# Transformer layer: two modulated feed-forward blocks around a gated mixer

A Trainium2 kernel in Tile, and a series of changes to it. Each change is traced through the code, then its result is given.

The kernel runs a modulated feed-forward block, a mixer and a second feed-forward block over 256 tokens of width 2048, with the residual `x` kept in SBUF. Weights arrive by DMA as fp32, ScalarE and VectorE split them into high and low parts, and `prod` adds three TensorE matmuls per 128-row chunk into a PSUM tile. The first 14 gate and up units of the first block run in `lead`, which walks the 16 chunks in the five `STEPS` and keeps the partial sums of 13 of them in SBUF tiles `part`; the other gate and up units accumulate whole in PSUM. Modulation jobs, transposes and gate rows are interleaved by `fill` and `step`. The framework derives all semaphores from tile accesses, `issue_after` adds order on one engine, and each tag's `bufs` bounds how many tiles are live.

## The inputs

The reference program's inputs, by name, type and shape:

~~~text
x: float32 [1, 256, 2048]
c: float32 [1, 2048]
w_ada: float32 [1, 2048, 18432]
b_ada: float32 [1, 18432]
ffn1_pre_g: float32 [1, 2048]
ffn1_post_g: float32 [1, 2048]
ffn1_w_gate: float32 [1, 2048, 5632]
ffn1_w_up: float32 [1, 2048, 5632]
ffn1_w_down: float32 [1, 5632, 2048]
mix_pre_g: float32 [1, 2048]
mix_post_g: float32 [1, 2048]
w_in: float32 [1, 2048, 7184]
gdn_conv_w: float32 [1, 4, 3072]
gdn_a_log: float32 [1, 8]
gdn_dt_bias: float32 [1, 8]
gdn_norm_g: float32 [1, 128]
w_out: float32 [1, 2048, 2048]
ffn2_pre_g: float32 [1, 2048]
ffn2_post_g: float32 [1, 2048]
ffn2_w_gate: float32 [1, 2048, 5632]
ffn2_w_up: float32 [1, 2048, 5632]
ffn2_w_down: float32 [1, 5632, 2048]
~~~

## The kernel

This version passes the check below. Parts that the changes do not touch are left out, as marked.

~~~python
from contextlib import ExitStack, nullcontext
import numpy as np
import concourse.bass as bass
import concourse.bacc as bacc
import concourse.tile as tile
from concourse import bass_utils, mybir
F32 = mybir.dt.float32
F32R = mybir.dt.float32r
I32 = mybir.dt.int32
BF16 = mybir.dt.bfloat16
AF = mybir.ActivationFunctionType
ALU = mybir.AluOpType
AX = mybir.AxisListType
PSUM = bass.MemoryType.PSUM
P = 128
SEQ = 256
NT = SEQ // P
D = 2048
KC = D // P
NF = 5632 // 512
PARTS = (range(0, 4), range(4, 8), range(8, NF))
W2 = 2 * P
EPS = 1e-6
SCALE = 128.0 ** -0.5
NEG = -1e30
MAGIC1 = float(0x5F3759DF)
MAGIC = float(0x5F3759DF - (3 << 23) - (1 << 31))
LEAD = 14
STEPS = ((0, 2), (2, 5), (5, 8), (8, 12), (12, 16))
DRAIN, EARLY = 2, 1
FILL1, FILL2, FILL3 = 0.56, 0.76, 0.2
RB, WB = 4, 4
NB4, NB2 = 7, 12
WARM, WARM0 = (10, 18), 5
APART = 6
OFF = 16
LAG_G, LAG_ROWS, LAG_SUMS, LAG_TURN = 6, 2, 4, 1
BANKS6 = ["acc"] * 4 + ["mix"] * 2
LEVELS = (2, 4, 8, 16, 32, 64)
C_Z, C_AB, C_MQ, C_MK, C_MV = 3072, 4096, 4112, 5136, 6160
def constants():
    i = np.arange(P)
    f = np.float32
    c = {}
    c["ident"] = np.eye(P)
    c["ones"] = np.ones((P, P))
    c["tri"] = (i[:, None] <= i[None, :])
    c["emask"] = np.where(i[:, None] <= i[None, :], 0.0, NEG)
# ... lines 49 to 58 left out
    for k, v in c.items():
        m = k[0] == "m" or k in ("emask", "smask")
        off[k] = (m, sum(w.shape[1] for w in cols[m]), v.shape[1])
        cols[m].append(v.astype(f))
    full, masks = (np.ascontiguousarray(np.concatenate(w, axis=1)) for w in cols)
    return full, masks.astype(mybir.dt.np(BF16)), off
CONST, MASKS, COFF = constants()
NC = CONST.shape[1]
class Layer:
    def __init__(self, nc, tc, dr):
        self.nc, self.tc, self.dr = nc, tc, dr
        self.jobs, self.credit = [], 0.0
        self.queues = ([], [], [])
        self.done = {}
    def step(self):
        for q in self.queues:
            while q:
                if next(q[0], True):
                    q.pop(0)
                    continue
                break
    def steps_left(self):
        while any(self.queues):
            self.step()
    def split(self, src, hi, lo):
        self.nc.scalar.copy(hi, src)
        return self.nc.vector.tensor_tensor(lo, src, hi.bitcast(F32), op=ALU.subtract)
    def wtile(self, src, extra=()):
        rows, cols = src.shape
        n, h = rows // P, 1024 // cols
        out = []
        for k in range(0, n, h):
            m = min(h, n - k)
            t = self.rawp.tile([P, h, cols], F32, name="raw", tag="raw")[:, :m]
            self.nc.sync.dma_start(t, src[k * P:(k + m) * P].rearrange("(c p) n -> p c n", p=P))
            hi, lo = extra.pop(0)() if extra else (self.wp.tile([P, h, cols], F32R, name="w" + n, tag="w" + n)
                                                   for n in ("hi", "lo"))
            hi, lo = hi[:, :m], lo[:, :m]
            self.low = self.split(t, hi, lo)
            out.append((hi, lo))
            self.fill()
        return lambda c: (out[c // h][0][:, c % h], out[c // h][1][:, c % h])
    def prod(self, out, a, b, first, last):
        mm = self.nc.tensor.matmul
        mm(out, a[0], b[0], start=first, stop=False)
        mm(out, a[0], b[1], start=False, stop=False)
        return mm(out, a[1], b[0], start=False, stop=last)
    def unit(self, acc, rows, src, col, stat, last=1, extra=()):
        rows = list(rows)
        groups = [[r] for r in rows[:-last]] + [rows[-last:]]
        for g in groups:
            ws = [self.wtile(src[r * 512:(r + 1) * 512, col:col + 512], extra) for r in g]
            for t in range(NT):
                s = slice(t * P, (t + 1) * P)
                for r, w in zip(g, ws):
                    for c in range(4):
                        hi, lo = stat(r * 4 + c)
                        self.mm = self.prod(acc[t], (hi[:, s], lo[:, s]), w(c), r == rows[0] and c == 0,
                                            r == rows[-1] and c == 3)
                self.step()
    def bank(self, kind, shape):
        b = self.banks[kind]
        b.append(b.pop(0))
        return self.psum.tile(shape, F32, name=kind, tag=b[-1], bufs=4 if b[-1] == "acc" else 2)
    def new_acc(self, tag=None):
        if tag:
            self.banks["acc"] = [tag] * 2
        return [self.bank("acc", [P, 512]) for _ in range(NT)]
    def h_at(self, k):
        return self.hT[k // 4][0][:, k % 4], self.hT[k // 4][1][:, k % 4]
    def fill(self):
        if self.jobs:
            self.credit += self.rate
            while self.credit >= 1 and self.jobs:
                self.credit -= 1
                self.jobs.pop(0)()
    def after(self, eng):
        done = self.done.pop(eng, None)
        return self.tc.issue_after(done.ins) if done else nullcontext()
    def drain(self):
        while self.jobs:
            self.jobs.pop(0)()
    def ada_piece(self, acc, v, k, h, w, eng):
        n = w.shape[1]
        r, cols = (v * KC + k) * P, slice(h * n, (h + 1) * n)
        eng.dma_start(w, self.dr["w_adaT"][r:r + P, cols])
        self.nc.vector.scalar_tensor_tensor(w, w, 1.0, self.scb[:, cols], op0=ALU.mult, op1=ALU.mult,
                                            accum_out=acc[:, h, k:k + 1])
    def ada_jobs(self, v, ks):
        st, parts = {}, D // self.aw
        def job(k, h):
            def go():
                if (k, h) == (ks[0], 0):
                    st["acc"] = self.sm.tile([P, 2, KC], F32, name="am", tag="am", bufs=1)
                w = self.adap.tile([P, self.aw], F32, name="ada", tag="ada")
                with self.after("dve"), self.tc.issue_after(self.low.ins):
                    self.ada_piece(st["acc"], v, k, h, w, self.nc.gpsimd)
                if (k, h) == (ks[-1], parts - 1):
                    self.fin(v, slice(ks[0], ks[-1] + 1), st["acc"], parts)
            return go
        return [job(k, h) for k in ks for h in range(parts)]
    def k(self, name):
        m, o, n = COFF[name]
        if m:
            return self.masks[:, o:o + n]
        return self.cst[:, o:o + n] if o < W2 else self.mcst[:, o - W2:o - W2 + n]
    def fin(self, v, ks, acc, parts):
        i, m = v // 3, v % 3
        out = (self.sh, self.d, self.gc)[m][i][:, ks]
        at = lambda n: self.bgt[:, n * KC + ks.start:n * KC + ks.stop]
        w = self.nc.vector
        w.tensor_tensor(out, acc[:, 0, ks], at(v), op=ALU.add)
        if parts == 2:
            w.tensor_tensor(out, out, acc[:, 1, ks], op=ALU.add)
        if m == 1:
            w.scalar_tensor_tensor(out, out, 1.0, at(9 + i), op0=ALU.add, op1=ALU.mult)
        if m == 2:
            w.scalar_tensor_tensor(out, out, 1.0 if i == 1 else 0.5, at(12 + i), op0=ALU.mult, op1=ALU.mult)
            if ks.stop == KC:
                self.queues[2].append(self.gate_out(i))
    def gate_out(self, i):
        nc = self.nc
        for _ in range(LAG_ROWS):
            yield
        ps = self.bank("ms", [P, P])[:KC]
        nc.tensor.transpose(ps, self.gc[i], self.k("ident"))
        row = self.tmp.tile([P, P], F32, name="grow", **self.junk)[:KC]
        nc.scalar.copy(row, ps)
        nc.gpsimd.dma_start(self.gd[i].rearrange("o (k p) -> (o k) p", p=P), row)
        yield
    def gate_rows(self, i, n):
        G = self.tmp.tile([P, 512], F32, name="G", **self.gtag)
        self.nc.gpsimd.dma_start(G, self.gd[i][:, n * 512:(n + 1) * 512].broadcast_to([P, 512]))
        return G
    def load_c(self):
        rows = [self.tmp.tile([1, D // 2], F32, name="row", tag="t4", bufs=2) for _ in range(2)]
        for h, row in enumerate(rows):
            self.nc.sync.dma_start(row, self.dr["c"][:, h * D // 2:(h + 1) * D // 2])
        return rows
    def spread_c(self, rows):
        nc = self.nc
        one = self.tmp.tile([1, P], F32, name="one", **self.junk)
        nc.vector.memset(one, 1.0)
        for n in range(4):
            ps = self.bank("acc", [P, 512])
            nc.tensor.matmul(ps, one, rows[n // 2][:, n % 2 * 512:n % 2 * 512 + 512], start=True, stop=True)
            nc.scalar.activation(self.scb[:, n * 512:(n + 1) * 512], ps, AF.Silu)
    def rsqrt(self, out, t, tag):
        v = self.nc.vector
        u = self.sm.tile(list(t.shape), F32, name="rq_u", tag=tag)
        v.tensor_scalar(out.bitcast(I32), t.bitcast(I32), 1, None, op0=ALU.logical_shift_right)
        v.tensor_scalar(out.bitcast(I32), out.bitcast(I32), -1.0, MAGIC, op0=ALU.mult, op1=ALU.add)
        for a2 in (64.0, 16.0, 4.0):
            v.scalar_tensor_tensor(u, out, a2, out, op0=ALU.mult, op1=ALU.mult)
            v.tensor_tensor(u, u, t, op=ALU.mult)
            last = v.scalar_tensor_tensor(out, u, 3.0, out, op0=ALU.subtract, op1=ALU.mult)
        return last
    def rsqrt1(self, out, t, tag):
        v = self.nc.vector
        u, tq = (self.sm.tile([P, 1], F32, name="rq_" + n, tag=tag + n) for n in "uq")
        v.tensor_scalar(out.bitcast(I32), t.bitcast(I32), 1, None, op0=ALU.logical_shift_right)
        v.tensor_scalar(out.bitcast(I32), out.bitcast(I32), -1.0, MAGIC1, op0=ALU.mult, op1=ALU.add)
        v.tensor_scalar(tq, t, -2.0 ** -13, None, op0=ALU.mult)
        for sc, c in ((t, 3.0), (t, 12.0), (tq, -3.0 / 32)):
            v.scalar_tensor_tensor(u, out, sc, out, op0=ALU.mult, op1=ALU.mult)
            last = v.scalar_tensor_tensor(out, u, c, out, op0=ALU.subtract, op1=ALU.mult)
        return last
    def rstd(self, parts, n, tag):
        s, r = (self.sm.tile([P, NT], F32, name=tag + m, tag=tag + m) for m in "sr")
        self.nc.vector.tensor_reduce(s, parts, axis=AX.X, op=ALU.add)
        self.nc.vector.tensor_scalar(s, s, 1.0 / n, EPS, op0=ALU.mult, op1=ALU.add)
        for t in range(NT):
            last = self.rsqrt1(r[:, t:t + 1], s[:, t:t + 1], tag)
        return r, last
    def new_h(self):
        self.hT = [[self.hp.tile([P, 4, SEQ], F32R, name=f"h{p}{g}", tag=f"h{p}{g}") for p in "hl"]
                   for g in range(4)]
    def diag(self, dg, t, s, eng=None):
        if eng:
            return eng.activation(dg[:, t], self.k("ident"), AF.Copy, scale=s[:, t:t + 1])
        return self.nc.vector.tensor_scalar(dg[:, t], self.k("ident"), s[:, t:t + 1], None, op0=ALU.mult)
    def warm(self, i):
        h = self.hT[3][0]
        with self.tc.issue_after(self.mm.ins):
            ps = self.bank("ms", [P, 512])
            for n in range(WARM[i]):
                self.nc.tensor.matmul(ps, h[:, 0, :P], h[:, 0:2], start=True, stop=True)
    def make_h(self, i, terms, ks, ts=range(NT)):
        nc = self.nc
        s = slice(ts[0] * P, (ts[-1] + 1) * P)
        for j in range(ks[0] // 2, ks[-1] // 2 + 1):
            kk = [k for k in ks if k // 2 == j]
            m = len(kk)
            full = self.tmp.tile([P, 2, SEQ], F32, name="hfull", **self.junk)
            ps = self.bank("ms", [P, 2, SEQ])
            for e, k in enumerate(kk):
                for t in ts:
                    out = ps[:, e, t * P:(t + 1) * P]
                    if len(terms[0]) == 1:
                        self.mm = nc.tensor.transpose(out, terms[0][0](t, k), self.k("ident"))
                        continue
                    for n, (src, dg) in enumerate(terms):
                        nc.tensor.matmul(out, src(t, k), dg[:, t], start=n == 0, stop=n == len(terms) - 1)
            for e, k in enumerate(kk):
                act = nc.scalar.activation(full[:, e, s], ps[:, e, s], AF.Identity, bias=self.sh[i][:, k:k + 1],
                                           scale=self.d[i][:, k:k + 1])
            hi, lo = (a[:, kk[0] % 4:kk[0] % 4 + m, s] for a in self.hT[kk[0] // 4])
            nc.vector.tensor_copy(hi, full[:, :m, s])
            last = nc.vector.tensor_tensor(lo, full[:, :m, s], hi.bitcast(F32), op=ALU.subtract)
        return act, last
    def square_sum(self, src, acc):
        junk = self.tmp.tile([P, 512], F32, name="junk", **self.junk)
        self.nc.scalar.activation(junk, src, AF.Square, accum_out=acc)
    def stats(self):
        return self.sm.tile([P, 4, NT, 4], F32, name="stats", tag="stats")
    def x_squares(self, st):
        for n in range(4):
            for t in range(NT):
                self.square_sum(self.x[:, t, n * 512:(n + 1) * 512], st[:, 3, t, n:n + 1])
                yield
    def y_block(self, n, t, y, src, st, G, nxt):
        v = self.nc.vector
        self.square_sum(src, st[:, 0, t, n:n + 1])
        if not nxt and n == 3:
            self.G3 = G
            return
        v.tensor_tensor(y, src, G, op=ALU.mult)
        if nxt:
            junk = self.tmp.tile([P, 512], F32, name="junk", **self.junk)
            v.scalar_tensor_tensor(junk, y, 2.0, self.x[:, t, n * 512:(n + 1) * 512], op0=ALU.mult, op1=ALU.mult,
                                   accum_out=st[:, 1, t, n:n + 1])
            self.square_sum(y, st[:, 2, t, n:n + 1])
    def finish(self, i, ys, st, first=None):
        self.drain()
        self.steps_left()
        nc = self.nc
        v = nc.vector
        x = lambda n, t: self.x[:, t, n * 512:(n + 1) * 512]
        def add(n, t):
            return v.scalar_tensor_tensor(x(n, t), ys[n][:, t], r[:, t:t + 1], x(n, t), op0=ALU.mult, op1=ALU.add)
        if first is None:
            r = self.sm.tile([P, NT], F32, name="ry", tag="ry")
            for t in range(NT):
                rt = r[:, t:t + 1]
                a = self.sm.tile([P, 1], F32, name="ra", tag="ra")
                v.tensor_reduce(a, st[:, 0, t], axis=AX.X, op=ALU.add)
                v.tensor_scalar(a, a, 1.0 / D, EPS, op0=ALU.mult, op1=ALU.add)
                self.rsqrt1(rt, a, "ra")
                for n in range(4):
                    if n == 3:
                        nc.gpsimd.tensor_tensor(ys[n][:, t], ys[n][:, t], self.G3, op=ALU.mult)
                    if t == 0 and n > 1:
                        u = self.tmp.tile([P, 512], F32, name="ry", tag="t4", bufs=2)
                        nc.scalar.activation(u, ys[n][:, t], AF.Copy, scale=rt)
                        nc.gpsimd.tensor_tensor(x(n, t), x(n, t), u, op=ALU.add)
                    else:
                        with self.tc.issue_after(self.tail.ins) if n == 1 and t == 0 else nullcontext():
                            add(n, t)
                    nc.sync.dma_start(self.dr["out"][t * P:(t + 1) * P, n * 512:(n + 1) * 512], x(n, t))
            return
        r, r2, rr = (self.sm.tile([P, NT], F32, name=m, tag=m) for m in ("fr", "fr2", "frr"))
        dg = self.tmp.tile([P, 2, NT, P], F32, name="dg", **self.junk)
        for t in range(NT):
            su, b = (self.sm.tile([P, 4], F32, name=m, tag=m) for m in ("su", "sb"))
            a = self.sm.tile([P, 1], F32, name="fa", tag="fa")
# ... lines 324 to 333 left out
            done = v.tensor_tensor(rr[:, t:t + 1], rt, r2[:, t:t + 1], op=ALU.mult)
            self.diag(dg[:, 0], t, r2)
            act = self.diag(dg[:, 1], t, rr, nc.scalar)
        cut = lambda f: lambda t, k: f(t, k)[:, k % 4 * P:(k % 4 + 1) * P]
        xk = cut(lambda t, k: x(k // 4, t)), dg[:, 0]
        yk = cut(lambda t, k: ys[k // 4][:, t]), dg[:, 1]
        xs = {}
        xsk = cut(lambda t, k: xs[t]),
        self.warm(i)
        self.new_h()
        src, col = first
        acc = self.new_acc("acc")
        ends, mms, w = {-1: (act, done)}, [], {}
        def held(*after):
            st = ExitStack()
            for i in after:
                st.enter_context(self.tc.issue_after(i.ins))
            return st
        def chunk(k, ts):
            n = k // 4
            if n and k % 4 == 0:
                with held(ends[k - 5][1]):
                    for t in ts:
                        add(n, t)
                        xs[t] = self.tmp.tile([P, 512], F32, name="xs", **self.gtag)
                        nc.scalar.activation(xs[t], x(n, t), AF.Copy, scale=r2[:, t:t + 1])
            with held(*mms[-1:]):
                ends[k] = self.make_h(i + 1, (xsk,) if n else (xk, yk), (k,), ts)
        def weights(p):
            with held(*ends[p * 2 - 1] if 0 < p < 4 else ()):
                w[p] = self.wtile(src[p * W2:(p + 1) * W2, col:col + 512])
        def products(k, ts):
            hi, lo = self.h_at(k)
            for t in ts:
                s = slice(t * P, (t + 1) * P)
                mm = self.prod(acc[t], (hi[:, s], lo[:, s]), w[k // 2](k % 2), k == 0, k == KC - 1)
            mms.append(mm)
        todo = [(k, (t,)) for t in range(NT) for k in range(APART)] + [(k, range(NT)) for k in range(APART, KC)]
        for m in range(len(todo) + 2):
            if m < len(todo):
                k, ts = todo[m]
                chunk(k, ts)
                if k % 2 == 0 and k // 2 not in w:
                    weights(k // 2)
            if m > 1:
                products(*todo[m - 2])
        dve = ends[KC - 1][1]
        with self.tc.issue_after(dve.ins):
            for t in range(NT):
                self.done["dve"] = add(0, t)
        return acc
    def ffn(self, i, wg, wu, wd, start=None, first=None):
        nc = self.nc
        units = [(m, n) for n in range(NF) for m in "gu"]
        src = {"g": wg, "u": wu}
        gT = {}
        def product(u, acc, place=None):
            m, n = u
            if m == "g":
                gT[n] = sl = place or self.tmp.tile([P, NT, 512], F32, name="silu", tag="t4", bufs=2)
                for t in range(NT):
                    nc.scalar.activation(sl[:, t], acc[t], AF.Silu)
                return
            sl = gT[n]
            for t in range(NT):
                nc.vector.tensor_tensor(sl[:, t], sl[:, t], acc[t], op=ALU.mult)
        def turn(n):
            sl, pss = gT[n], []
            for j in range(2):
                ps = self.bank("ms", [P, 2, SEQ])
                for e in range(2):
                    for t in range(NT):
                        c = j * 2 + e
                        nc.tensor.transpose(ps[:, e, t * P:(t + 1) * P], sl[:, t, c * P:(c + 1) * P], self.k("ident"))
                pss.append(ps)
            hi = self.gp.tile([P, 4, SEQ], F32R, name="ghi", tag="ghi")
            lo = self.gp.tile([P, 4, SEQ], F32R, name="glo", tag="glo")
            for j, ps in enumerate(pss):
                jj = slice(j * 2, j * 2 + 2)
                self.split(ps, hi[:, jj], lo[:, jj])
            gT[n] = (hi, lo)
        def ring():
            return [self.gp.tile([P, 2, 512], F32R, name="w" + n, tag="g" + n) for n in ("hi", "lo")]
        def piece():
            t = self.adap.tile([P, 2, 2, 512], F32R, name="wada", tag="ada")
            return t[:, 0], t[:, 1]
        def later(n):
            for _ in range(LAG_TURN):
                yield
            turn(n)
        ys = [None] * 4
        st = self.stats()
        lead = self.lead(units[:LEAD], src, start, product, turn) if start else ()
        for nth, blocks in enumerate(PARTS):
            for n in blocks:
                if (("u", n) in lead):
                    if nth:
                        turn(n)
                    continue
                for m in "gu":
                    acc, first = first or self.new_acc(), None
                    if (m, n) != units[0]:
                        self.unit(acc, range(4), src[m], n * 512, self.h_at)
                    product((m, n), acc)
                self.queues[1].append(later(n))
            last = nth == len(PARTS) - 1
            base = blocks[0]
            stat = lambda k: (gT[base + k // 4][0][:, k % 4], gT[base + k // 4][1][:, k % 4])
            if last and i < 2:
                self.queues[0].append(self.x_squares(st))
            for n in range(4):
                acc = self.new_acc()
                if last:
                    G = self.gate_rows(i, n)
                end = last and n == 3
                self.unit(acc, range(len(blocks)), wd[base * 512:], n * 512, stat, 3 if end else 1,
                          [ring, piece] if end else [])
                if nth == 0:
                    ys[n] = self.tmp.tile([P, NT, 512], F32, name=f"y{n}", tag=f"y{n}")
                for t in range(NT):
                    y = ys[n][:, t]
                    if nth == 0:
                        nc.scalar.copy(y, acc[t])
                        continue
                    to = y if not last or i == n - 1 == 2 else self.tmp.tile([P, 512], F32, name="ysum", **self.junk)
                    self.tail = nc.vector.tensor_tensor(to, y, acc[t], op=ALU.add)
                    if last:
                        self.y_block(n, t, y, to, st, G, i < 2)
        return ys, st
    def lead(self, units, src, start, product, turn):
        nc = self.nc
        kept = {units[0]: self.new_acc("mix")}
        part = {}
        for n, u in enumerate(units[1:]):
            pool, tag = (self.gp, "glo" if n % 2 else "ghi") if n < 8 else (self.tmp, f"y{n - 8}")
            part[u] = pool.tile([P, NT, 512], F32, name="part", tag=tag)
        start.h(*STEPS[0])
        with self.tc.issue_after(self.mm.ins):
            ps = self.bank("ms", [P, 512])
            for n in range(WARM0):
                nc.tensor.matmul(ps[:, :SEQ], self.k("ident"), self.scb[:, :SEQ], start=True, stop=True)
        for nth, (k0, k1) in enumerate(STEPS):
            if k1 < KC:
                start(*STEPS[nth + 1])
                self.rate = len(self.jobs) / ((len(units) - DRAIN) * ((k1 - k0 + 1) // 2))
            else:
                self.plan((2, 4, 3), FILL1)
                units = units[2:10] + units[:2] + units[10:]
            for m, u in enumerate(units):
                if k1 < KC:
                    if m == len(units) - DRAIN:
                        self.drain()
                    if m == len(units) - EARLY:
                        start.h(*STEPS[nth + 1])
                w = self.wtile(src[u[0]][k0 * P:k1 * P, u[1] * 512:(u[1] + 1) * 512])
                acc = kept.get(u) or self.new_acc("acc")
                first = u in part or k0 == 0
                for t in range(NT):
                    s = slice(t * P, (t + 1) * P)
                    for k in range(k0, k1):
                        hi, lo = self.h_at(k)
                        self.prod(acc[t], (hi[:, s], lo[:, s]), w(k - k0), first and k == k0,
                                  k == (k1 if u in part else KC) - 1)
                    if u in part:
                        pt = part[u][:, t]
                        if k0 == 0:
                            nc.scalar.copy(pt, acc[t])
                        else:
                            nc.vector.tensor_tensor(pt, pt, acc[t], op=ALU.add)
                if k1 == KC:
                    here = u in part and u[1] in PARTS[0]
                    product(u, [part[u][:, t] for t in range(NT)] if u in part else acc, part[u] if here else None)
                    if u[0] == "u" and u[1] in PARTS[0]:
                        turn(u[1])
        self.banks["acc"] = BANKS6[:]
        return units
    def tok_unit(self, col):
        acc = self.new_acc()
        self.unit(acc, range(4), self.dr["w_in"], col, self.h_at)
        return acc
    def conv_unit(self, which, half):
        nc = self.nc
        pre = self.tmp.tile([P, 4, SEQ], F32, name="qkv"[which] + "T", tag="b4", bufs=NB4)
        for c in range(4):
            col = which * 1024 + half * 512 + c * P
            w = self.wtile(self.dr["w_in"][:, col:col + P])
            ps = self.bank("acc", [P, SEQ])
            for k in range(KC):
                self.prod(ps, w(k), self.h_at(k), k == 0, k == KC - 1)
                if k % 8 == 7:
                    self.step()
# ... lines 525 to 527 left out
            for j in range(1, 4):
                nc.vector.scalar_tensor_tensor(pre[:, c, j:], ps[:, :SEQ - j], cw(3 - j), pre[:, c, j:],
                                               op0=ALU.mult, op1=ALU.add)
        nc.scalar.activation(pre, pre, AF.Silu)
        return pre
    def norm_sums(self, t, ss):
        nc = self.nc
        sq = self.tmp.tile([P, 4, SEQ], F32, name="sq", tag="b4", bufs=NB4)
# ... lines 536 to 545 left out
    def gates(self):
        nc = self.nc
        v = nc.vector
        one = lambda shp, n: self.yp.tile(shp, F32, name=n)
        S = [P, NT, 8]
        self.beta, g, G, t, e, p = (one(S, n) for n in ("beta", "g", "G", "gt", "ge", "gp_"))
        w = self.tmp.tile([P, KC, 16], F32, name="wab", tag="b2", bufs=NB2)
# ... lines 553 to 555 left out
        ab = self.tmp.tile([P, KC, 32], F32R, name="ab", tag="b2", bufs=NB2)
# ... lines 557 to 564 left out
        r = self.tmp.tile([P, SEQ], F32, name="abT", tag="b2", bufs=NB2)[0:32]
# ... lines 566 to 605 left out
    def z_unit(self, half, z, acc=None):
        nc = self.nc
        acc = acc or self.tok_unit(C_Z + half * 512)
        for t in range(NT):
            nc.scalar.activation(z[:, t].rearrange("p h d -> p (h d)"), acc[t], AF.Silu)
            nc.vector.tensor_tensor(z[:, t], z[:, t], self.ng[:, None, :].to_broadcast([P, 4, P]), op=ALU.mult)
    def gdn(self, half, qT, kT, vT, ssq, ssk, o):
# ... lines 613 to 617 left out
        sm = lambda n, shp=(P, NT, 4): self.sm.tile(list(shp), F32, name=n, tag=n)
        b2 = lambda n: self.tmp.tile(B4, F32, name=n, tag="b2", bufs=NB2)
# ... lines 620 to 623 left out
        def each(lhs, rhs):
            ps = ms()
            for p in range(4):
                mm(ps[:, p], lhs(p), rhs(p), start=True, stop=True)
            return ps
        def flip(src):
            ps = ms()
            for p in range(4):
                nc.tensor.transpose(ps[:, p], src(p), ident)
            return ps
        at = lambda t: lambda p: t[:, p]
        E, L, T, M, X = ([b2(n) for _ in range(NT)] for n in ("E", "L", "T", "M", "X"))
# ... lines 636 to 689 left out
        S = b2("S")
        nc.scalar.copy(S, each(at(kt), at(w0)))
        yield
        R, Q = b2("R"), b2("Q")
# ... lines 694 to 717 left out
    def kb(self, name):
        return self.k(name)[:, None, :].to_broadcast([P, 4, P])
# ... lines 720 to 732 left out
    def rope_unit(self, col, name):
# ... lines 734 to 736 left out
        r = self.tmp.tile([P, NT, 4, P], F32, name=name + "r", tag="b4", bufs=NB4)
        for t in range(NT):
            nc.scalar.copy(r[:, t].rearrange("p h d -> p (h d)"), acc[t])
            a = acc[t].rearrange("p (h d) -> p h d", h=4)
            u = self.sm.tile([P, 4, 4, 16], F32, name="ru", tag="ru")
# ... lines 742 to 750 left out
    def moba(self, half, raw, V):
# ... lines 752 to 758 left out
        b2 = lambda n: self.tmp.tile([P, 3 * P], F32, name=n, tag="b2", bufs=NB2)
        qk = []
        for r in raw:
            t = self.tmp.tile([P, 4, SEQ], F32, name="mt", tag="b4", bufs=NB4)
# ... lines 763 to 772 left out
        def scores(p):
            ps = ms(3 * P)
            mm(ps[:, 0:P], qT[:, p, 0:P], kT[:, p, 0:P], start=True, stop=True)
            mm(ps[:, P:3 * P], qT[:, p, P:2 * P], kT[:, p], start=True, stop=True)
            s = st[p]["s"] = b2("S")
            v.tensor_tensor(s, ps, self.k("smask"), op=ALU.add)
            nb = st[p]["nb"] = self.sm.tile([P, 2], F32, name="nb", tag="nb")
            for t in range(NT):
                v.tensor_reduce(nb[:, t:t + 1], s[:, part[t]], axis=AX.X, op=ALU.max)
            v.tensor_scalar(nb, nb, -SCALE, None, op0=ALU.mult)
        def soft(p):
            s, nb = st[p]["s"], st[p]["nb"]
            den = self.sm.tile([P, 2], F32, name="den", tag="den")
            for t in range(NT):
                nc.scalar.activation(s[:, part[t]], s[:, part[t]], AF.Exp, bias=nb[:, t:t + 1], scale=SCALE,
                                     accum_out=den[:, t:t + 1])
            v.reciprocal(den, den)
            for t in range(NT):
                v.tensor_scalar(s[:, part[t]], s[:, part[t]], den[:, t:t + 1], None, op0=ALU.mult)
        def turn(p):
            s = st[p]["s"]
            ps = ms(3 * P)
            for b in range(3):
                nc.tensor.transpose(ps[:, b * P:(b + 1) * P], s[:, b * P:(b + 1) * P], ident)
            pt = st[p]["pt"] = b2("PT")
            nc.scalar.copy(pt, ps)
        def values(p):
            pt = st[p]["pt"]
            ps = ms(SEQ)
            mm(ps[:, 0:P], V[:, 0, p], pt[:, 0:P], start=True, stop=True)
            mm(ps[:, P:], V[:, 0, p], pt[:, P:2 * P], start=True, stop=False)
            mm(ps[:, P:], V[:, 1, p], pt[:, 2 * P:], start=False, stop=True)
            self.split(ps, hi[:, p], lo[:, p])
# ... lines 806 to 811 left out
    def mixer(self, acc):
        nc = self.nc
        self.adt = self.yp.tile([P, 16], F32, name="adt")
        self.yT = [[self.yp.tile([P, 4, SEQ], F32R, name=f"yt{p}{g}") for p in "hl"] for g in range(4)]
        self.masks = self.yp.tile([P, MASKS.shape[1]], BF16, name="masks")
        nc.gpsimd.dma_start(self.masks, self.dr["masks"])
        self.mcst = self.yp.tile([P, NC - W2], F32, name="mcst")
        nc.gpsimd.dma_start(self.mcst, self.dr["const"][:, W2:])
        self.conv = self.yp.tile([P, 96], F32, name="convw")
        nc.gpsimd.dma_start(self.conv, self.dr["conv"])
        self.ng = self.yp.tile([P, P], F32, name="ng")
        nc.gpsimd.dma_start(self.ng, self.dr["ng"].broadcast_to([P, P]))
        t4 = lambda n: self.tmp.tile([P, NT, 4, P], F32, name=n, tag="b4", bufs=NB4)
# ... lines 825 to 828 left out
        for half in range(2):
            ssk, ssq = (self.sm.tile([P, NT, 4], F32, name="ss", tag="ss", bufs=4) for _ in range(2))
# ... lines 831 to 839 left out
        for half in range(2):
# ... lines 841 to 843 left out
            V = t4("V")
# ... lines 845 to 848 left out
        self.z_unit(1, z1)
        qa.append(self.gdn_gate(1, o, z1))
        ys = []
        st = self.stats()
        qb.append(self.x_squares(st))
        stat = lambda k: (self.yT[k // 4][0][:, k % 4], self.yT[k // 4][1][:, k % 4])
        for n in range(4):
            acc = self.new_acc()
            G = self.gate_rows(1, n)
            self.unit(acc, (0, 2, 3, 1), self.dr["w_out"], n * 512, stat, 2 if n == 3 else 1)
            y = self.tmp.tile([P, NT, 512], F32, name=f"y{n}", tag="b4", bufs=NB4)
            ys.append(y)
            for t in range(NT):
                self.y_block(n, t, y[:, t], acc[t], st, G, True)
        return ys, st
    def pools(self, st, names):
        for n, (bufs, space) in names.items():
            kw = {"space": space} if space else {}
            setattr(self, n, st.enter_context(self.tc.tile_pool(name=n, bufs=bufs, reuse_waits="tile", **kw)))
    def run(self, stages=3):
        nc, tc, dr = self.nc, self.tc, self.dr
        with ExitStack() as st:
            self.pools(st, {"cp": (1, None), "rawp": (RB, None), "wp": (WB, None),
                            "hp": (1, None), "sm": (2, None), "psum": (1, PSUM)})
            self.banks = {"acc": BANKS6[:], "ms": ["ms"]}
            self.bgt = self.cp.tile([P, 15 * KC], F32, name="bgt")
            self.cst = self.cp.tile([P, W2], F32, name="cst")
            self.x = self.cp.tile([P, NT, D], F32, name="x")
            self.scb = self.cp.tile([P, D], F32, name="scb")
            self.sh, self.d, self.gc = ([self.cp.tile([P, KC], F32, name=f"{n}{i}") for i in range(3)]
                                        for n in ("sh", "d", "gc"))
            self.pools(st, {"dramp": (1, bass.MemoryType.DRAM)})
            self.gd = [self.dramp.tile([1, D], F32, name=f"gd{i}") for i in range(3)]
            with ExitStack() as s1:
                self.aw = D
                self.pools(s1, {"gp": (4, None), "adap": (2, None), "tmp": (1, None)})
                self.gp.tile([P, OFF], F32, name="off", bufs=1)
                self.junk = {"tag": "junk", "bufs": 3}
                self.gtag = {"tag": "G", "bufs": 2}
                def start(k0, k1):
                    self.jobs = [f for v in (1, 0) for f in self.ada_jobs(v, range(k0, k1))]
                row = self.load_c()
                nc.sync.dma_start(self.cst, dr["const"][:, :W2])
                nc.sync.dma_start(self.bgt, dr["bg"])
                k0, k1 = STEPS[0]
                am = self.tmp.tile([P, 512], F32, name="am0", **self.gtag)
                am = am[:, :4 * KC].rearrange("p (v h k) -> p v h k", v=2, h=2)
                xs = self.sm.tile([P, NT, 2], F32, name="xs", tag="xs")
                first = [(v, k) for v in (1, 0) for k in range(k0, k1)]
                def pieces(h):
                    for n, (v, k) in enumerate(first):
                        if h and n > 1:
                            w = self.adap.tile([P, D], F32, name="ada0", tag="ada")[:, :D // 2]
                        else:
                            w = self.gp.tile([P, D // 2], F32, name="ada0", tag="ghi" if n % 2 else "glo")
                        self.ada_piece(am[:, v], v, k, h, w, nc.sync)
                self.spread_c(row)
                for t in range(NT):
                    nc.sync.dma_start(self.x[:, t], dr["x"][t * P:(t + 1) * P])
                pieces(0)
                junk = self.gp.tile([P, D // 2], F32, name="sq", tag="ghi")
                for t in range(NT):
                    for h in range(2):
                        nc.scalar.activation(junk, self.x[:, t, h * D // 2:(h + 1) * D // 2], AF.Square,
                                             accum_out=xs[:, t, h:h + 1])
                r, last = self.rstd(xs, D, "rx")
# ... lines 915 to 919 left out
                def h(k0, k1):
                    xs = self.tmp.tile([P, NT, 512], F32, name="xs", tag="t4", bufs=2)
                    for t in range(NT):
                        nc.scalar.activation(xs[:, t, :(k1 - k0) * P], self.x[:, t, k0 * P:k1 * P], AF.Copy,
                                             scale=r[:, t:t + 1])
                    self.make_h(0, ((lambda t, k: xs[:, t, (k - k0) * P:(k - k0 + 1) * P],),), range(k0, k1))
# ... lines 926 to 940 left out
            with ExitStack() as s3:
# ... lines 942 to 944 left out
                self.gp.tile([P, OFF], F32, name="off", bufs=1)
# ... lines 946 to 950 left out
    def plan(self, vs, rate):
        self.jobs, self.rate, self.credit = [], rate * 1024 / self.aw, 0.0
        for v in vs:
            self.jobs += self.ada_jobs(v, range(KC))
def kernel(x, c, w_ada, b_ada, ffn1_pre_g, ffn1_post_g, ffn1_w_gate, ffn1_w_up, ffn1_w_down,
# ... lines 956 to 973 left out
    dr = {k: nc.dram_tensor(k, v.shape, BF16 if k == "masks" else F32, kind="ExternalInput").ap()
          for k, v in ins.items()}
    dr["out"] = nc.dram_tensor("out", (SEQ, D), F32, kind="ExternalOutput").ap()
# ... lines 977 to 981 left out
~~~

## The check

Each version is built for the chip and then run in the instruction-level simulator with its race detector on. The run must end, and the outputs must be finite and agree with the reference within bounds. A version can fail by a data race (a PSUM bank conflict among them), a semaphore race, a deadlock, NaN or inf, wrong values, a read of memory that it has not written, or a refusal by the build. The simulator fills memory that was never written with NaN and refuses most reads of bytes that still belong to an earlier tile. Tile gives a tile its slot at its first write; tiles of one tag take their slots in the order in which the code first writes them, while other ready work may be reordered; a deadlock over slots is found when the kernel is built.

## Change 1, to the kernel above

~~~diff
--- before.py
+++ after.py
@@ -174,21 +174,22 @@
             w.scalar_tensor_tensor(out, out, 1.0, at(9 + i), op0=ALU.add, op1=ALU.mult)
         if m == 2:
             w.scalar_tensor_tensor(out, out, 1.0 if i == 1 else 0.5, at(12 + i), op0=ALU.mult, op1=ALU.mult)
-            if ks.stop == KC:
-                self.queues[2].append(self.gate_out(i))
-    def gate_out(self, i):
-        nc = self.nc
-        for _ in range(LAG_ROWS):
-            yield
-        ps = self.bank("ms", [P, P])[:KC]
-        nc.tensor.transpose(ps, self.gc[i], self.k("ident"))
-        row = self.tmp.tile([P, P], F32, name="grow", **self.junk)[:KC]
-        nc.scalar.copy(row, ps)
-        nc.gpsimd.dma_start(self.gd[i].rearrange("o (k p) -> (o k) p", p=P), row)
-        yield
     def gate_rows(self, i, n):
+        nc = self.nc
         G = self.tmp.tile([P, 512], F32, name="G", **self.gtag)
-        self.nc.gpsimd.dma_start(G, self.gd[i][:, n * 512:(n + 1) * 512].broadcast_to([P, 512]))
+        def stages():
+            dg = self.tmp.tile([P, 4, P], F32, name="dg", **self.junk)
+            for c in range(4):
+                k = n * 4 + c
+                nc.vector.tensor_scalar(dg[:, c], self.k("ident"), self.gc[i][:, k:k + 1], None, op0=ALU.mult)
+            for _ in range(LAG_ROWS):
+                yield
+            ps = self.bank("ms", [P, 4, P])
+            for c in range(4):
+                nc.tensor.matmul(ps[:, c], self.k("ones"), dg[:, c], start=True, stop=True)
+            nc.scalar.copy(G, ps.rearrange("p c n -> p (c n)"))
+            yield
+        self.queues[2].append(stages())
         return G
     def load_c(self):
         rows = [self.tmp.tile([1, D // 2], F32, name="row", tag="t4", bufs=2) for _ in range(2)]
~~~

The change replaces the DRAM round trip of the gate with stages queued by `gate_rows`, which spread `gc[i]` over `G` by a matmul of `ones` with diagonal tiles. Two things are to be checked: whether `unit` calls `step` often enough for `stages` to write `G` before `y_block` reads it at every `n`, and whether `fin` has written all of `gc[i]` before `stages` reads it.

Each `step` resumes `stages` once. The first resume builds `dg` and stops at a `yield`, the second stops at the next (`LAG_ROWS` is 2), and the third writes `G` with `nc.scalar.copy`. The last of `PARTS` has 3 rows. For n 0 to 2 `unit` forms three groups of `NT` = 2 steps, six in all, so `G` is written in time. For n == 3 `ffn` passes `last` as 3: one group, two steps, and `stages` rests at its second `yield`.

With `i` = 0, `y_block` then executes `v.tensor_tensor(y, src, G, op=ALU.mult)`. No line has written this `G`; its copy is traced only by `steps_left` in `finish`. `self.gtag` has two slots, so the bytes read still belong to an earlier `G`, and nothing orders the read behind the later write.

`gc[0]` is completed by the sixteenth job, at `fill` 58 (0.28 jobs each), inside the first part's down units. `gate_rows(0, n)` is first called in the last part, so that place holds. The read of `G` is refused.

Verdict: it reads memory that it has not written, or goes out of bounds.

Result: the version read memory that it had not written, or went out of bounds.

~~~text
RuntimeError: Attempt to read data for sbuf tensor G_5952 (id: 1050) accessed memory that's potentially conflicting with
  - G_5658 (line 179, 
~~~

## Change 2, to the kernel above

~~~diff
--- before.py
+++ after.py
@@ -285,8 +285,8 @@
         v.tensor_tensor(y, src, G, op=ALU.mult)
         if nxt:
             junk = self.tmp.tile([P, 512], F32, name="junk", **self.junk)
-            v.scalar_tensor_tensor(junk, y, 2.0, self.x[:, t, n * 512:(n + 1) * 512], op0=ALU.mult, op1=ALU.mult,
-                                   accum_out=st[:, 1, t, n:n + 1])
+            self.cross = v.scalar_tensor_tensor(junk, y, 2.0, self.x[:, t, n * 512:(n + 1) * 512], op0=ALU.mult,
+                                                op1=ALU.mult, accum_out=st[:, 1, t, n:n + 1])
             self.square_sum(y, st[:, 2, t, n:n + 1])
     def finish(self, i, ys, st, first=None):
         self.drain()
@@ -301,19 +301,18 @@
             for t in range(NT):
                 rt = r[:, t:t + 1]
                 a = self.sm.tile([P, 1], F32, name="ra", tag="ra")
+                (nc.gpsimd, v)[t].tensor_tensor(ys[3][:, t], ys[3][:, t], self.G3, op=ALU.mult)
                 v.tensor_reduce(a, st[:, 0, t], axis=AX.X, op=ALU.add)
                 v.tensor_scalar(a, a, 1.0 / D, EPS, op0=ALU.mult, op1=ALU.add)
                 self.rsqrt1(rt, a, "ra")
-                for n in range(4):
-                    if n == 3:
-                        nc.gpsimd.tensor_tensor(ys[n][:, t], ys[n][:, t], self.G3, op=ALU.mult)
-                    if t == 0 and n > 1:
+                aside = (2, 3) if t == 0 else (0,)
+                for n in range(4) if t == 0 else (1, 2, 0, 3):
+                    if n in aside:
                         u = self.tmp.tile([P, 512], F32, name="ry", tag="t4", bufs=2)
                         nc.scalar.activation(u, ys[n][:, t], AF.Copy, scale=rt)
                         nc.gpsimd.tensor_tensor(x(n, t), x(n, t), u, op=ALU.add)
                     else:
-                        with self.tc.issue_after(self.tail.ins) if n == 1 and t == 0 else nullcontext():
-                            add(n, t)
+                        add(n, t)
                     nc.sync.dma_start(self.dr["out"][t * P:(t + 1) * P, n * 512:(n + 1) * 512], x(n, t))
             return
         r, r2, rr = (self.sm.tile([P, NT], F32, name=m, tag=m) for m in ("fr", "fr2", "frr"))
@@ -352,7 +351,7 @@
         def chunk(k, ts):
             n = k // 4
             if n and k % 4 == 0:
-                with held(ends[k - 5][1]):
+                with held(self.cross if k == 4 and ts[0] == 0 else ends[k - 5][1]):
                     for t in ts:
                         add(n, t)
                         xs[t] = self.tmp.tile([P, 512], F32, name="xs", **self.gtag)
~~~

The change reorders the last `finish` and redistributes its work over the engines, and it holds the first `add` of `chunk` at `k == 4` behind `self.cross`. Two things are to be checked: whether each `x(n, t)` receives its gated, scaled `ys` term exactly once before its `dma_start`, and whether `r`, `r2` and the `G` slots for `xs` are still obtained in an order free of deadlock.

For `t` 0 the loop visits 0, 1, 2, 3 with `aside` (2, 3); for `t` 1 it visits 1, 2, 0, 3 with `aside` (0,). Each visit takes one branch, `add` or the scaled `u` and a GpSimd add, and both write the `x(n, t)` that the next `dma_start` reads. `y_block` gated `ys` 0 to 2 and returned early for 3; the hoisted `tensor_tensor` gates `ys[3][:, t]` once per `t`, before its use. The three `u` tiles share two `t4` slots, and the third waits only for an earlier GpSimd add. The dropped `self.tail` edge carried order, not data.

`self.cross` is set by `y_block` under `nxt`, on the DVE, before `finish` begins, so the new edge points backwards on one engine. The writers of `r` and `r2` are traced before `chunk`, and the data dependences remain. `xs` takes tiles at `k` 4, 8 and 12 in unchanged order; with `i` = 0 the first pair waits for the reads of earlier `G` tiles in `y_block`, and the pairs at 8 and 12 wait for the transposes of the preceding four chunks, all traced earlier. No wait points forward, so both places hold.

Verdict: it passes the check.

Result: the version passed the check.

## Change 3, on top of change 2

~~~diff
--- before.py
+++ after.py
@@ -27,7 +27,7 @@
 MAGIC = float(0x5F3759DF - (3 << 23) - (1 << 31))
 LEAD = 14
 STEPS = ((0, 2), (2, 5), (5, 8), (8, 12), (12, 16))
-DRAIN, EARLY = 2, 1
+DRAIN, EARLY = 3, 2
 FILL1, FILL2, FILL3 = 0.56, 0.76, 0.2
 RB, WB = 4, 4
 NB4, NB2 = 7, 12
@@ -98,11 +98,12 @@
             out.append((hi, lo))
             self.fill()
         return lambda c: (out[c // h][0][:, c % h], out[c // h][1][:, c % h])
-    def prod(self, out, a, b, first, last):
-        mm = self.nc.tensor.matmul
-        mm(out, a[0], b[0], start=first, stop=False)
-        mm(out, a[0], b[1], start=False, stop=False)
-        return mm(out, a[1], b[0], start=False, stop=last)
+    def prod(self, out, a, b, first, last, seeded=False):
+        def mm(x, y, start=False, stop=False):
+            return self.nc.tensor.matmul(out, x, y, start=start, stop=stop, skip_group_check=seeded)
+        mm(a[0], b[0], start=first)
+        mm(a[0], b[1])
+        return mm(a[1], b[0], stop=last)
     def unit(self, acc, rows, src, col, stat, last=1, extra=()):
         rows = list(rows)
         groups = [[r] for r in rows[:-last]] + [rows[-last:]]
@@ -462,7 +463,7 @@
     def lead(self, units, src, start, product, turn):
         nc = self.nc
         kept = {units[0]: self.new_acc("mix")}
-        part = {}
+        part, seeds = {}, units[1::2]
         for n, u in enumerate(units[1:]):
             pool, tag = (self.gp, "glo" if n % 2 else "ghi") if n < 8 else (self.tmp, f"y{n - 8}")
             part[u] = pool.tile([P, NT, 512], F32, name="part", tag=tag)
@@ -486,22 +487,27 @@
                         start.h(*STEPS[nth + 1])
                 w = self.wtile(src[u[0]][k0 * P:k1 * P, u[1] * 512:(u[1] + 1) * 512])
                 acc = kept.get(u) or self.new_acc("acc")
-                first = u in part or k0 == 0
+                here = u in part and u[1] in PARTS[0] and k1 == KC
+                seeded = u in part and k0 > 0 and (u in seeds or here)
+                if seeded:
+                    for t in range(NT):
+                        nc.scalar.copy(acc[t], part[u][:, t])
+                first = (u in part or k0 == 0) and not seeded
                 for t in range(NT):
                     s = slice(t * P, (t + 1) * P)
                     for k in range(k0, k1):
                         hi, lo = self.h_at(k)
                         self.prod(acc[t], (hi[:, s], lo[:, s]), w(k - k0), first and k == k0,
-                                  k == (k1 if u in part else KC) - 1)
-                    if u in part:
+                                  k == (k1 if u in part else KC) - 1, seeded)
+                    if u in part and not here:
                         pt = part[u][:, t]
-                        if k0 == 0:
+                        if k0 == 0 or seeded:
                             nc.scalar.copy(pt, acc[t])
                         else:
                             nc.vector.tensor_tensor(pt, pt, acc[t], op=ALU.add)
                 if k1 == KC:
                     here = u in part and u[1] in PARTS[0]
-                    product(u, [part[u][:, t] for t in range(NT)] if u in part else acc, part[u] if here else None)
+                    product(u, acc, part[u] if here else None)
                     if u[0] == "u" and u[1] in PARTS[0]:
                         turn(u[1])
         self.banks["acc"] = BANKS6[:]
~~~

The change seeds `acc` from `part` for some units and steps of `lead`, passes `acc` to `product` for every unit, and raises `DRAIN` and `EARLY`. Two things are to be checked: whether `acc` holds the sum over all `KC` chunks for every unit when `product` reads it, and whether each such `acc` can be released, given the `t4` slots, before later units need its bank.

`PARTS[0]` is `range(0, 4)` and `seeds` holds only "u" units. In the last step ("g", 4), ("g", 5) and ("g", 6) are therefore neither `here` nor seeded: `first` is true and `acc` gets chunks 12 to 15 alone, yet `product` reads it. Those three sums are wrong; the other units hold all 16 chunks. Slots are settled when the kernel is built, so the second place is met first.

The `t4` tiles go to ("g", 4), ("g", 0), ("g", 5), ("g", 6) in that order. `turn(0)` frees one of two slots; blocks 4 and 5 hold both until `turn(4)`. The silu of ("g", 6) has none, so its two `acc` tiles and the two of ("u", 6) fill the 4 banks, of which the first down unit needs two.

`turn(4)` takes `ms` tiles after `gate_out(0)`, which needs the sixteenth job of `v` 2. At 0.28 jobs per `fill` that job follows the `self.low` of the down units' thirtieth piece. With `WB` 4, that piece needs the first down unit's matmuls, which need those banks.

Verdict: it deadlocks.

Result: the version deadlocked.

~~~text
DeadlockException: Deadlock detected!
Tile silu_2897 (needed by I-2898, InstActivation from kernel.py::395) is waiting for a slot of tag 't4' of pool 'tmp' (bufs=2); all of that tag's slots are held by silu_2614, silu_2807.
Tile acc_2944 (needed by I-2961, InstMatmult from kernel.py::103) is waiting for a slot of tag 'acc' (without tag= or offset=, a tile's tag is its name) of pool 'psum' (bufs=4); all of that tag's slots are held by acc_2869, acc_2870, acc_2912, acc_2913.
Tile whi_3023 (needed by I-3025, InstTensorCopy from kernel.py::84) is waiting for a slot of tag 'whi' (without tag= or offset=, a tile's tag is its name) of pool 'wp' (bufs=4); all of that tag's slots are held by whi_2948, whi_2957, whi_2987, whi_2993.
[cut]
~~~

## Change 4, on top of change 2

~~~diff
--- before.py
+++ after.py
@@ -27,7 +27,7 @@
 MAGIC = float(0x5F3759DF - (3 << 23) - (1 << 31))
 LEAD = 14
 STEPS = ((0, 2), (2, 5), (5, 8), (8, 12), (12, 16))
-DRAIN, EARLY = 2, 1
+DRAIN, EARLY = 3, 2
 FILL1, FILL2, FILL3 = 0.56, 0.76, 0.2
 RB, WB = 4, 4
 NB4, NB2 = 7, 12
@@ -98,11 +98,12 @@
             out.append((hi, lo))
             self.fill()
         return lambda c: (out[c // h][0][:, c % h], out[c // h][1][:, c % h])
-    def prod(self, out, a, b, first, last):
-        mm = self.nc.tensor.matmul
-        mm(out, a[0], b[0], start=first, stop=False)
-        mm(out, a[0], b[1], start=False, stop=False)
-        return mm(out, a[1], b[0], start=False, stop=last)
+    def prod(self, out, a, b, first, last, seeded=False):
+        def mm(x, y, start=False, stop=False):
+            return self.nc.tensor.matmul(out, x, y, start=start, stop=stop, skip_group_check=seeded)
+        mm(a[0], b[0], start=first)
+        mm(a[0], b[1])
+        return mm(a[1], b[0], stop=last)
     def unit(self, acc, rows, src, col, stat, last=1, extra=()):
         rows = list(rows)
         groups = [[r] for r in rows[:-last]] + [rows[-last:]]
@@ -462,7 +463,7 @@
     def lead(self, units, src, start, product, turn):
         nc = self.nc
         kept = {units[0]: self.new_acc("mix")}
-        part = {}
+        part, seeds = {}, units[1::2]
         for n, u in enumerate(units[1:]):
             pool, tag = (self.gp, "glo" if n % 2 else "ghi") if n < 8 else (self.tmp, f"y{n - 8}")
             part[u] = pool.tile([P, NT, 512], F32, name="part", tag=tag)
@@ -486,22 +487,27 @@
                         start.h(*STEPS[nth + 1])
                 w = self.wtile(src[u[0]][k0 * P:k1 * P, u[1] * 512:(u[1] + 1) * 512])
                 acc = kept.get(u) or self.new_acc("acc")
-                first = u in part or k0 == 0
+                here = u in part and u[1] in PARTS[0] and k1 == KC
+                seeded = u in part and k0 > 0 and (u in seeds or here)
+                if seeded:
+                    for t in range(NT):
+                        nc.scalar.copy(acc[t], part[u][:, t])
+                first = (u in part or k0 == 0) and not seeded
                 for t in range(NT):
                     s = slice(t * P, (t + 1) * P)
                     for k in range(k0, k1):
                         hi, lo = self.h_at(k)
                         self.prod(acc[t], (hi[:, s], lo[:, s]), w(k - k0), first and k == k0,
-                                  k == (k1 if u in part else KC) - 1)
-                    if u in part:
+                                  k == (k1 if u in part else KC) - 1, seeded)
+                    if u in part and k1 < KC:
                         pt = part[u][:, t]
-                        if k0 == 0:
+                        if k0 == 0 or seeded:
                             nc.scalar.copy(pt, acc[t])
                         else:
                             nc.vector.tensor_tensor(pt, pt, acc[t], op=ALU.add)
                 if k1 == KC:
-                    here = u in part and u[1] in PARTS[0]
-                    product(u, [part[u][:, t] for t in range(NT)] if u in part else acc, part[u] if here else None)
+                    held = u in part and not here
+                    product(u, [part[u][:, t] for t in range(NT)] if held else acc, part[u] if here else None)
                     if u[0] == "u" and u[1] in PARTS[0]:
                         turn(u[1])
         self.banks["acc"] = BANKS6[:]
~~~

The change seeds `acc` from `part` for some units and steps of `lead`, lets `product` read `acc` or `part` according to `held`, and raises `DRAIN` and `EARLY`. Two things are to be checked: whether the seeded `start=False` matmuls find written bits set over all of `acc`, and whether the source that `product` reads contains every step of `STEPS` for each unit.

Before any seeded step, `spread_c` and the 13 `part` units of step 0 have written the four `acc` banks with `start=True` matmuls over [128, 512]. The Trainium skill's page "PSUM — Partial Sum Buffer" says such writes set the bits of their columns and ScalarE writes change none, so each `start=False` matmul adds to the copied seed. The first place holds.

After step (8, 12) every `part[u]` holds chunks 0 to 11. In step (12, 16) the guard `if u in part and k1 < KC` is false, so nothing is written back. `PARTS[0]` is `range(0, 4)`, so `held` is true for "g" and "u" of blocks 4, 5 and 6, and `product` reads `part[u]`. For these "u" units `acc` is seeded and complete, but no line reads it; for the "g" units `acc` holds chunks 12 to 15 alone, also unread.

Six units thus pass 12 of 16 chunks to the silu and the multiply. Three of the 11 blocks, 1536 of 5632 hidden columns, reach the down-projection with finite but wrong values.

Verdict: it gives wrong values.

Result: the version gave wrong values.

~~~text
output 0 (1, 256, 2048): relative error 1.923e-01 (under 2e-2 is asked for); farthest at (0, 53, 29): -1.3516806364059448 for 1.2208844423294067
~~~
